# A change to a kernel

A Trainium2 kernel in raw Bass for eight cores. Each change is traced through the code before it is run; then its result is given, and at the end why.

## The inputs

From the reference program:

~~~python
D_MODEL = 1024
BATCH = 4
SEQ = 8192
DEPTH = 2
NORM_EPS = 1e-5
N_EVEN = (DEPTH + 1) // 2
N_ODD = DEPTH // 2
POOL_WINDOWS = (2, 4, 8, 16)
N_POOL_GROUPS = len(POOL_WINDOWS)
POOL_WIDTH = D_MODEL
POOL_GC = POOL_WIDTH // N_POOL_GROUPS
CONV_WIDTH = D_MODEL
CONV_K = 3
EVEN_WIDTH = POOL_WIDTH + CONV_WIDTH
EVEN_IN = POOL_WIDTH + 3 * CONV_WIDTH + EVEN_WIDTH
HEAD_DIM = 64
N_HEADS = D_MODEL // HEAD_DIM
N_KV_HEADS = 2
GROUP = N_HEADS // N_KV_HEADS
ATTN_WIDTH = N_HEADS * HEAD_DIM
KV_WIDTH = N_KV_HEADS * HEAD_DIM
ODD_IN = ATTN_WIDTH + 2 * KV_WIDTH + ATTN_WIDTH
WINDOW = 128
Q_BLOCK = 128
ROPE_THETA = 500000.0
ROT_DIMS = HEAD_DIM // 4
def setup_inputs(seed: int = 0) -> dict:
    key = jax.random.key(seed)
    ks = jax.random.split(key, 16)
    nrm = jax.random.normal
    f32 = jnp.float32
    x = nrm(ks[0], (BATCH, SEQ, D_MODEL), f32)
    positions = jnp.broadcast_to(jnp.arange(SEQ, dtype=jnp.int32), (BATCH, SEQ))
    norm_g = 1.0 + 0.02 * nrm(ks[1], (DEPTH, D_MODEL), f32)
    w_in_even = nrm(ks[2], (N_EVEN, D_MODEL, EVEN_IN), f32) * D_MODEL ** -0.5
    w_pool = nrm(ks[3], (N_EVEN, N_POOL_GROUPS, POOL_GC, POOL_GC), f32) * POOL_GC ** -0.5
    pool_scale = 1.0 + 0.02 * nrm(ks[4], (N_EVEN, POOL_WIDTH), f32)
    conv_w = nrm(ks[5], (N_EVEN, CONV_K, CONV_WIDTH), f32) * CONV_K ** -0.5
    w_out_even = nrm(ks[6], (N_EVEN, EVEN_WIDTH, D_MODEL), f32) * EVEN_WIDTH ** -0.5
    w_in_odd = nrm(ks[7], (N_ODD, D_MODEL, ODD_IN), f32) * D_MODEL ** -0.5
    b_in_odd = 0.02 * nrm(ks[8], (N_ODD, ODD_IN), f32)
    attn_sinks = nrm(ks[9], (N_ODD, N_HEADS), f32)
    w_out_odd = nrm(ks[10], (N_ODD, ATTN_WIDTH, D_MODEL), f32) * ATTN_WIDTH ** -0.5
    b_out_odd = 0.02 * nrm(ks[11], (N_ODD, D_MODEL), f32)
    final_norm_g = 1.0 + 0.02 * nrm(ks[12], (D_MODEL,), f32)
    return {"x": x, "positions": positions, "norm_g": norm_g,
            "w_in_even": w_in_even, "w_pool": w_pool, "pool_scale": pool_scale,
            "conv_w": conv_w, "w_out_even": w_out_even,
            "w_in_odd": w_in_odd, "b_in_odd": b_in_odd, "attn_sinks": attn_sinks,
            "w_out_odd": w_out_odd, "b_out_odd": b_out_odd,
            "final_norm_g": final_norm_g}
~~~

## The kernel

This version passes the check below. Parts that the changes do not touch are left out, as marked.

~~~python
from contextlib import ExitStack
import numpy as np
import concourse.bass as bass
import concourse.mybir as mybir
from concourse.bass_utils import run_bass_kernel_spmd
F32 = mybir.dt.float32
BF16 = mybir.dt.bfloat16
I32 = mybir.dt.int32
AF = mybir.ActivationFunctionType
ALU = mybir.AluOpType
AX = mybir.AxisListType
NCORES = 8
DM = 1024
TOK = 4096
HALO = 128
HIST = 16
TL = HALO + TOK
EPS = 1e-5
NEG = -1.0e9
TWO_PI = 6.283185307179586
C1 = 6.28125
C2 = TWO_PI - C1
PI_SAFE = 3.1415925
HALF_PI = 1.5707963267948966
TILE_BLOCKS = [list(range(4 * i, 4 * i + 4)) for i in range(7)] + [[28], [29, 30, 31, 32]]
NT0 = len(TILE_BLOCKS)
NB0 = 33
UNITS = [("B", j) for j in range(8)] + [("A", c) for c in range(8)]
KC_ORDER = list(range(8, 16)) + list(range(8))
NT1 = 8
NB1 = 32
C_G = 0
C_PS = 16
C_CW = 24
C_BK = 48
C_BQ = 49
C_BZ = 57
C_INVF = 65
C_NEG = 66
C_MHALF = 67
C_KV = 68
NCST = 70
R_BOUT = 0
R_FG = 1024
NROW = 2048
V_BV = 0
V_NSINK = 128
NVEC = 144
W1_K, W1_V, W1_Q, W1_Z, W1_O = 0, 1, 2, 10, 18
class Signal:
    def __init__(self, step=1):
        self.step = step
        self.at = {}
        self.sem = None
        self.n = 0
    def bind(self, sem):
        self.sem = sem
        self.n = 0
    def inc(self, key):
        self.n += self.step
        self.at[key] = self.n
        return self.sem, self.step
    def of(self, key):
        return self.sem, self.at.get(key, 1)
COMPUTE = (
    "mm",
    "sq", "ybf", "foldS", "uhist", "hhist", "ucp", "silz", "hcp", "v0s", "silg", "tsin", "kcp", "kad", "qcp", "zs", "pexp",
    "es", "fsq", "fsc",
    "ident", "ropd", "foldV", "whist", "chist", "yTd", "y1d", "scan", "pcor", "pool", "abig", "cu", "v1", "v2",
    "gz", "resid", "init1", "neg", "cmb", "mx", "nm", "den", "rcp", "nrm", "gate", "finV", "rt", "vd",
    "idf", "mtri", "rs0", "rs", "uhead", "utail", "wtail", "chead", "ctail", "bmul", "ka", "kb", "kr", "kcy", "qad",
    "dm", "pu", "pl", "fin",
)
DMAS = (
    ["cstd", "pcd", "vecd", "fgd", "posd", "xh"] + ["hb%d" % i for i in range(4)] + ["tb%d" % i for i in range(3)] + ["x%d" % i for i in range(8)]
    + ["wl%d" % i for i in range(15)] + ["hs%d" % i for i in range(8)] + ["ys%d" % i for i in range(2)]
    + ["yl%d" % i for i in range(8)] + ["nt%d" % i for i in range(2)] + ["tq%d" % i for i in range(2)] + ["tk%d" % i for i in range(2)]
    + ["qd%d" % i for i in range(8)] + ["qr%d" % i for i in range(3)]
    + ["xk%d" % i for i in range(2)] + ["pT%d" % i for i in range(2)]
)
def layer0_steps():
    steps = []
    first = TILE_BLOCKS[0]
    for pair in (first[:2], first[2:], ["h"]):
        for what in ("n0s", "n0y", "n0T"):
            steps += [(what, 0, b) for b in pair]
    late = []
    for i, blocks in enumerate(TILE_BLOCKS):
        nxt = TILE_BLOCKS[i + 1] if i + 1 < NT0 else []
        for k in range(len(UNITS)):
            steps.append(("unit", i, k))
            if late:
                steps += late.pop(0)
            if k == 9:
                steps += [("n0s", i + 1, b) for b in nxt[:2]]
            if k == 11:
                steps += [("n0y", i + 1, b) for b in nxt[:2]]
        rest = nxt[2:]
        steps += [("n0T", i + 1, b) for b in nxt[:2]]
        steps += [("n0s", i + 1, b) for b in rest]
        if not nxt:
            for st, b in enumerate(blocks):
                steps.append(("op", i, b))
                if st >= 1:
                    steps.append(("n1s", i, blocks[st - 1]))
                if st >= 2:
                    steps.append(("n1T", i, blocks[st - 2]))
                if st >= 1:
                    steps.append(("n1y", i, blocks[st - 1]))
            steps += [("n1s", i, blocks[-1]), ("n1T", i, blocks[-2]), ("n1y", i, blocks[-1]), ("n1T", i, blocks[-1])]
            break
        if len(blocks) == 4:
            steps.append(("op", i, blocks[0]))
            for r in rest:
                steps += [("n0y", i + 1, r), ("n0t", i + 1, r)]
            steps += [("op", i, blocks[1]), ("n1s", i, blocks[0]), ("op", i, blocks[2])]
            steps += [("n0g", i + 1, r) for r in rest]
            steps += [("n1s", i, blocks[1]), ("op", i, blocks[3])]
        else:
            steps += [("op", i, blocks[0]), ("n1s", i, blocks[0])]
            for r in rest:
                steps += [("n0y", i + 1, r), ("n0T", i + 1, r)]
        steps += [("n1y", i, blocks[0]), ("n1t", i, blocks[0])]
        late = [[] for _ in range(len(blocks) + 1)]
        for st, b in enumerate(blocks):
            if st >= 1:
                late[st - 1] += [("n1y", i, b), ("n1t", i, b)]
            if st >= 2:
                late[st - 2].append(("n1s", i, b))
            late[st + 1] = [("n1g", i, b), ("n1w", i, b)] + late[st + 1]
    return steps
def layer1_tensor_order():
    order = [("k", -1, 0), ("v", -1, 0)] + [("q", 0, j) for j in range(4)] + [("k", 0, 0)]
    order += [("q", 0, j) for j in range(4, 8)] + [("v", 0, 0)] + [("z", 0, c) for c in range(4)]
    def fills(n):
        t = n // 4 + 1
        if n % 2:
            t, c = ((n + 1) // 4, 0) if n % 4 == 3 else (n // 4, 4)
            steps = [("z", t, c + k) for k in range(4)]
        else:
            steps = [("v", t, 0)] if n % 4 else [("k", t, 0)]
            steps += [("q", t, 2 * (n % 4) + j) for j in range(4)]
        return steps if t < NT1 else []
    for n in range(NB1 + 1):
        b, c, d = n - 1, n - 2, n - 3
        fill = fills(n)
        if n % 2:
            period = [("sv", n, 0), ("pt", b, 0), ("op", d, 1), ("sv", n, 1), ("fill", 0, 0), ("pt", b, 1), ("fill", 0, 0),
                      ("fa", c, 0), ("fill", 0, 0), ("fill", 0, 0), ("sv", n, 2), ("op", c, 0), ("sv", n, 3)]
            period += fills(n + 1)[:1]
        else:
            period = [("sv", n, 0), ("pt", b, 0), ("op", d, 1), ("sv", n, 1), ("fill", 0, 0), ("fill", 0, 0), ("fa", c, 0),
                      ("sv", n, 2), ("pt", b, 1), ("fill", 0, 0), ("sv", n, 3), ("op", c, 0), ("fill", 0, 0)]
            if n == 0:
                period.insert(0, ("fill", 0, 0))
            else:
                fill = fill[1:]
            if n == NB1:
                period = [("sv", n, 0), ("pt", b, 0), ("op", d, 1), ("sv", n, 1), ("fa", c, 0), ("sv", n, 2), ("pt", b, 1),
                          ("sv", n, 3), ("sv", n + 1, 0), ("op", c, 0), ("sv", n + 1, 1), ("op", c, 1), ("fa", b, 0),
                          ("op", b, 0), ("op", b, 1)]
        for what, m, j in period:
            if what == "fill":
                order += [fill.pop(0)] if fill else []
            elif what in ("sv", "k", "v", "q", "z") or 0 <= m < NB1:
                order.append((what, m, j))
    return order
def values_of(n, j):
    m, y = (n - 2, j + 2) if j < 2 else (n - 1, j - 2)
    return (m, y) if 0 <= m < NB1 else None
STEP_US = {"sv": 0.75, "pt": 0.0, "fa": 0.5, "op": 1.95, "k": 1.75, "q": 1.75, "z": 1.75, "v": 1.85}
AFTER = {
    "k": [("ACT", "kc", 0.1), ("SP", "kx", 0.8), ("POOL", "kr", 5.0), ("ACT", "kd", 15.0), ("SP", "tk", 15.0)],
    "q": [("DVE", "rt", 0.1), ("ACT", "qc", 0.1), ("POOL", "qa", 1.7), ("SP", "qd", 1.5), ("SP", "tq", 3.0)],
    "v": [("DVE", "vd", 0.1)],
    "z": [("ACT", "zs", 0.1)],
    "sv": [("DVE", "sv", 0.1), ("ACT", "ex", 2.9), ("POOL", "dm", 2.6)],
    "pt": [("POOL", "pl", 0.1)],
    "fa": [("DVE", "ga", 0.1)],
    "op": [("DVE", "rs", 0.1), ("ACT", "fs", 1.2), ("POOL", "fr", 3.2), ("ACT", "fn", 8.0), ("POOL", "ff", 9.5),
           ("SP", "st", 12.5), ("SP", "hl", 15.5)],
}
def layer1_orders():
    orders = {"ACT": [], "DVE": [], "POOL": [], "SP": []}
    now = 0.0
    late = {}
    for no, (what, i, j) in enumerate(layer1_tensor_order()):
        if what == "sv":
            two = (i, j - 2) if j >= 2 else (i - 1, j + 2)
            if two in late and late[two][0] > now:
                orders["ACT"].append((now, -1, ("ex",) + two))
            elif two in late:
                orders["ACT"].append(late[two] + (("ex",) + two,))
        if what == "sv" and j == 0 and i < NB1:
            if i % 4 == 1:
                orders["POOL"].append((now, no, ("kcy", i // 4, 0)))
            if i % 4 == 2:
                orders["SP"].append((now, no, ("yl", i // 4 + 2, 0)))
            if i == 0:
                orders["POOL"].append((now, no, ("fg", 0, 0)))
                orders["SP"].append((now, no, ("hl", -1, 0)))
        now += STEP_US[what]
        if what == "sv" and j == 0 and 1 <= i <= NB1:
            orders["ACT"].append((now + 3.0, no, ("es", i - 1, 0)))
        if what == "sv" and j == 1:
            table = now + 3.0
        for eng, name, lag in AFTER[what]:
            if i == NB1 - 1 and name in ("fn", "ff"):
                if name == "ff" and j:
                    orders["DVE"].append((now + lag, no, ("ff", i, j)))
                continue
            if j == 0 and name in ("fs", "fr", "fn", "ff", "st", "hl"):
                continue
            if name == "dm" and (j != 3 or i >= NB1):
                continue
            if name == "ex":
                if i < NB1:
                    late[(i, j)] = (now + lag, no)
                    if j % 2:
                        orders["SP"].append((now + lag + 1.3, no, ("pt", i, j // 2)))
                continue
            if name == "rt" and j >= 2 or name == "qc" and j < 2 or name in ("qa", "tq") and j != 1 or name == "qd" and j == 0:
                continue
            when = now + (min(lag, 6.0) if i < 0 else lag)
            if name == "zs" and (i, j // 4) != (0, 0):
                when = max(when, table)
            orders[eng].append((when, no, (name, i, j)))
    return {eng: [step for _, _, step in sorted(steps)] for eng, steps in orders.items()}
def build():
    sig = {name: Signal() for name in COMPUTE}
    sig.update({name: Signal(16) for name in DMAS})
    bank_of = {}
    write_program(sig, bank_of)
    return write_program(sig, bank_of)
def custom_ap(ap, dims):
    return type(ap)(tensor=ap.tensor, offset=ap.offset, ap=dims)
def write_program(sig, bank_of):
    nc = bass.Bass("TRN2", target_bir_lowering=False)
    stack = ExitStack()
    for name, s in sig.items():
        s.bind(stack.enter_context(nc.semaphore("s_" + name)))
    mm = sig["mm"]
    def din(name, shape, dt=F32):
        return nc.dram_tensor(name, shape, dt, kind="ExternalInput").ap()
# ... lines 245 to 257 left out
    out_d = nc.dram_tensor("out", [TOK, DM], F32, kind="ExternalOutput").ap()
    h1_d = nc.dram_tensor("h1d", [TOK, DM], F32, kind="Internal").ap()
    y1_d = nc.dram_tensor("y1d", [NB0, 128, 1024], BF16, kind="Internal").ap()
    q_d = nc.dram_tensor("qd", [2, 128, 8, 512], BF16, kind="Internal").ap()
    tab_d = nc.dram_tensor("tabd", [24, TL], F32, kind="Internal").ap()
    def sbuf(where, name, shape, dt):
        return where.enter_context(nc.sbuf_tensor(name, shape, dt))
    cst = sbuf(stack, "cstt", [128, NCST], F32)
    identb = sbuf(stack, "identb", [128, 128], BF16)
    msk = sbuf(stack, "msk", [128, 128], F32)
    ss = sbuf(stack, "ss", [128, 2, NB0 + 1], F32)
    rstd = sbuf(stack, "rstd", [128, 2, NB0 + 1], F32)
    fss = sbuf(stack, "fss", [128, 32], F32)
    frs = sbuf(stack, "frs", [128, 32], F32)
# ... lines 272 to 279 left out
    SU = [sbuf(a0, "SU%d" % i, [128, 528], F32) for i in range(2)]
    SW = [sbuf(a0, "SW%d" % i, [128, 512], F32) for i in range(2)]
    SZ = [sbuf(a0, "SZ%d" % i, [128, 512], F32) for i in range(2)]
# ... lines 283 to 299 left out
    XP = sbuf(a1, "XP", [32, 512], F32)
# ... lines 301 to 305 left out
    P = sbuf(a1, "P", [128, 2, 2, 8, 128], BF16)
    PF = sbuf(a1, "PF", [128, 2, 8, 128], BF16)
    PU = sbuf(a1, "PU", [128, 2, 8, 128], BF16)
    PL = sbuf(a1, "PL", [128, 2, 8, 128], BF16)
# ... lines 310 to 317 left out
    ps = stack.enter_context(nc.psum_tensor("ps", [128, 8, 512], F32))
    def col(i):
        return cst[:, i:i + 1]
    def we_chunk(kind, idx, part):
        if kind == "B":
            return we[:, 4 * idx + part, :]
        return we[:, 32 + 8 * part + idx, :]
    def nblk(i):
        return len(TILE_BLOCKS[i])
    l0 = layer0_steps()
    l1 = layer1_orders()
    yslot = {}
    yprev = {}
    order = [(s[0][1], s[2]) for s in l0 if s[0] in ("n0y", "n1y")]
    squares = [(s[0][1], s[2]) for s in l0 if s[0] in ("n0s", "n1s")]
    by_dma = {(s[0][1], s[2]) for s in l0 if s[0] in ("n0t", "n1t")}
    for no, who in enumerate(order):
        yslot[who] = no % 2
        yprev[who] = order[no - 2] if no >= 2 else None
    hslot = {b: b % 8 for b in range(NB0)}
    hslot["h"] = 7
    def ncol(b):
        return NB0 if b == "h" else b
    def transposed(who):
        return sig["nt%d" % yslot[who]].of(who) if who in by_dma else mm.of(("nT",) + who)
    def unit_no(i, k):
        return i * len(UNITS) + k
    def unit_free(i, k):
        no = unit_no(i, k) - 2
        if no < 0:
            return []
        j, kk = divmod(no, len(UNITS))
        if UNITS[kk][0] == "B":
            return [("bmul", (j, kk)), ("ctail", (j, kk))]
        return [("abig", (j, kk)), ("utail", (j, kk)), ("wtail", (j, kk))]
    LAST0 = NT0 - 1
    last_unit = (LAST0, len(UNITS) - 1)
    block = stack.enter_context(nc.Block())
    def layer0_done(e):
        for b in range(25, 33):
            e.wait_ge(*sig["hs%d" % (b % 8)].of(b))
        e.wait_ge(*sig["ys1"].of(31))
        e.wait_ge(*sig["ys0"].of(32))
        e.wait_ge(*sig["ybf"].of(("1", 32)))
        e.wait_ge(*sig["bmul"].of((LAST0, 7)))
        e.wait_ge(*sig["abig"].of(last_unit))
        e.wait_ge(*sig["wtail"].of(last_unit))
    def table_rows(lo, rows, t0, n):
        return tab_d[lo:lo + rows, t0:t0 + n]
    @block.sync
    def _(e):
        e.dma_start(out=cst[:], in_=cst_d).then_inc(*sig["cstd"].inc(0))
        e.dma_start(out=SU[0][:, 0:264].bitcast(I32), in_=pos16).then_inc(*sig["posd"].inc(0))
        def load_x(b):
            if b != "h" and b >= 8:
                e.wait_ge(*sig["ybf"].of(("1", b - 8)))
                if b > 8:
                    e.wait_ge(*sig["hs%d" % (b % 8)].of(b - 8))
            if b == 7:
                e.wait_ge(*sig["ybf"].of(("0", "h")))
            e.dma_start(out=h[:, hslot[b], :], in_=x_ext[HIST + 128 * b:HIST + 128 * b + 128, :]).then_inc(
                *sig["x%d" % hslot[b]].inc(b))
        def tables_q(i):
            if i:
                e.wait_ge(*sig["rt"].of((i - 1, 1)))
            for g, lo in enumerate((0, 16)):
                src = table_rows(lo, 8, 128 + 512 * i, 512)
                e.dma_start(out=tq[:, g, :], in_=custom_ap(src, [[0, 16], [TL, 8], [1, 512]])).then_inc(
                    *sig["tq%d" % g].inc(i))
        def tables_k(i):
            t0, n = (0, 128) if i < 0 else (128 + 512 * i, 512)
            if i >= 0:
                e.wait_ge(*sig["kb"].of(i - 1))
            src = custom_ap(table_rows(0, 8, t0, n), [[0, 4], [TL, 8], [1, n]])
            e.dma_start(out=tk[:, 0, 0:n], in_=src).then_inc(*sig["tk0"].inc(i))
            for x in range(2):
                src = custom_ap(table_rows(8 + 8 * x, 8, t0, n), [[0, 2], [TL, 8], [1, n]])
                e.dma_start(out=tk[16 * x:16 * x + 16, 1, 0:n], in_=src).then_inc(*sig["tk1"].inc((i, x)))
        for b in TILE_BLOCKS[0]:
            load_x(b)
        e.dma_start(out=h[0:16, 7, :], in_=x_ext[0:16, :]).then_inc(*sig["xh"].inc(0))
        e.dma_start(out=pcorr[:], in_=pcorr_d).then_inc(*sig["pcd"].inc(0))
        for what, i, b in l0:
            if what == "unit" and b == 3 and i + 1 < NT0:
                if i == 0:
                    e.wait_ge(*mm.of(("gb", 0, 3)))
                for nb in TILE_BLOCKS[i + 1]:
                    load_x(nb)
            if what == "n1y" and b >= 1:
                e.wait_ge(*sig["resid"].of((0, b, 1)))
                e.dma_start(out=h1_d[128 * (b - 1):128 * b, :], in_=h[:, hslot[b], :]).then_inc(
                    *sig["hs%d" % hslot[b]].inc(b))
            if what in ("n0t", "n1t"):
                who = (what[1], b)
                e.wait_ge(*sig["ybf"].of(who))
                if what == "n0t":
                    e.wait_ge(*mm.of(("z", i - 1, len(UNITS) - 1)))
                    dst = yT[:, TILE_BLOCKS[i].index(b), :, :]
                else:
                    e.wait_ge(*(sig["ys%d" % (b % 2)].of(b - 2) if b >= 2 else mm.of(("fold", 3, 3))))
                    dst = y1s[:, b % 2, :].rearrange("p (k t) -> p k t", k=8)
                e.dma_start(out=dst, in_=ybuf[:, yslot[who], :], transpose=True).then_inc(*sig["nt%d" % yslot[who]].inc(who))
            if what in ("n1T", "n1w"):
                e.wait_ge(*sig["y1d"].of(b))
                e.dma_start(out=y1_d[b], in_=y1s[:, b % 2, :]).then_inc(*sig["ys%d" % (b % 2)].inc(b))
            if (what, i, b) == ("unit",) + last_unit:
# ... lines 424 to 427 left out
                for g in range(3):
                    e.wait_ge(*sig["tb%d" % g].of(0))
                tables_k(-1)
                tables_q(0)
                e.dma_start(out=vec[:], in_=vec_d).then_inc(*sig["vecd"].inc(0))
                for st in range(4):
                    e.wait_ge(*sig["ys%d" % ((1 + st) % 2)].of(1 + st))
                    e.dma_start(out=yL[:, 0, st, :, :].rearrange("p k t -> p (k t)"), in_=y1_d[1 + st]).then_inc(
                        *sig["yl%d" % st].inc(st))
        def load_yL(i):
            for st in range(4):
                b = 4 * i + st
                e.wait_ge(*sig["ys%d" % ((1 + b) % 2)].of(1 + b))
                e.dma_start(out=yL[:, i % 2, st, :, :].rearrange("p k t -> p (k t)"), in_=y1_d[1 + b]).then_inc(
                    *sig["yl%d" % (4 * (i % 2) + st)].inc(b))
        def load_h(n):
            if n >= 5:
                e.wait_ge(*sig["hs%d" % (n % 5)].of(("out", n - 5)))
            e.wait_ge(*sig["hb%d" % ((n + 1) % 4)].of(n + 1))
            e.dma_start(out=h1[:, n % 5, :], in_=h1_d[128 * n:128 * n + 128, :]).then_inc(*sig["x%d" % (n % 5)].inc(("1", n)))
        for what, i, j in l1["SP"]:
            if what == "tq" and i + 1 < NT1:
                tables_q(i + 1)
            if what == "tk" and i + 1 < NT1:
                tables_k(i + 1)
            if what == "yl" and i < NT1:
                e.wait_ge(*mm.of(("zl", i - 2, 7)))
                load_yL(i)
            if what == "hl":
                if i < 0:
                    layer0_done(e)
                    for n in range(5):
                        load_h(n)
                elif i + 5 < NB1:
                    load_h(i + 5)
            if what == "kx":
                n = 128 if i < 0 else 512
# ... lines 465 to 504 left out
    def _(e):
        emptied = {}
        count = [0]
        def claim(banks, key, *ends):
            for b in banks:
                for name, k in emptied.get(b, ()):
                    e.wait_ge(*sig[name].of(k))
            for b in banks:
                emptied[b] = ends
            bank_of[key] = banks[0]
            return banks[0]
        def ring():
            b = count[0] % 6
            count[0] += 1
            return [b]
        def proj(key, w, src, n, ends):
            b = claim(ring(), key, *ends)
            wk = w.rearrange("p (k n) -> p k n", k=8)
            for kc in range(8):
                r = e.matmul(out=ps[:, b, 0:n], lhsT=wk[:, kc, :], rhs=src(kc), start=kc == 0, stop=kc == 7)
            r.then_inc(*mm.inc(key))
        def transposes(key, ends, src, banks):
            b = claim(banks, key, *ends)
            p = ps[:, b, :].bitcast(BF16)
            for kc in range(8):
                r = e.transpose(out=p[:, kc * 128:(kc + 1) * 128], in_=src[:, kc * 128:(kc + 1) * 128], identity=identb[:])
            r.then_inc(*mm.inc(key))
        e.wait_ge(*sig["ident"].of(0))
        for what, i, b in l0:
            if what == "n0T" and b == "h":
                e.wait_ge(*sig["ybf"].of(("0", "h")))
                bk = claim(ring(), ("nT", "0", "h"), ("yTd", "h"))
# ... lines 537 to 540 left out
                r.then_inc(*mm.inc(("nT", "0", "h")))
            elif what in ("n0T", "n1T"):
                ly = what[1]
                e.wait_ge(*sig["ybf"].of((ly, b)))
                transposes(("nT", ly, b), [("yTd" if ly == "0" else "y1d", b)], ybuf[:, yslot[(ly, b)], :], ring())
            if what == "unit":
# ... lines 547 to 553 left out
                if i == 0:
# ... lines 555 to 577 left out
                    bk = claim(ring(), ("hist",) + u, ("chist" if kind == "B" else "uhist", u))
                    for o, (_, part) in enumerate(names):
                        w = we_chunk(kind, idx, part).rearrange("p (k n) -> p k n", k=8)
                        for kc in range(8):
# ... lines 582 to 586 left out
                else:
                    parts = [("u", [("ucp", u)]), ("z", [("silz", u)])]
                for part, (name, ends) in enumerate(parts):
                    proj((name,) + u, we_chunk(kind, idx, part), lambda kc: yT[:, 0:nb, kc, :], 128 * nb, ends)
            if what == "op":
                st = TILE_BLOCKS[i].index(b)
                for nh in range(2):
                    bk = claim(ring(), ("op", 0, b, nh), ("resid", (0, b, nh)))
                    for o, kc in enumerate(KC_ORDER):
                        if st == 0 and nh == 0:
                            e.wait_ge(*(sig["bmul"].of((i, kc - 8)) if kc >= 8 else sig["abig"].of((i, 8 + kc))))
# ... lines 598 to 604 left out
        def proj_bank():
            pj[0] += 1
            return [4 + pj[0] % 4]
        def proj1(key, w, src, n, ends):
            b = claim(proj_bank(), key, *ends)
            wk = w.rearrange("p (k n) -> p k n", k=8)
            for kc in range(8):
                r = e.matmul(out=ps[:, b, 0:n], lhsT=wk[:, kc, :], rhs=src(kc), start=kc == 0, stop=kc == 7)
            r.then_inc(*mm.inc(key))
        def y_tile(i):
            if i < 0:
                return lambda kc: yL[:, 1, 0, kc, :]
            return lambda kc: yL[:, i % 2, :, kc, :]
        arrived = set()
        for what, i, j in layer1_tensor_order():
            n = 128 if i < 0 else 512
            if what in "kqv" and i >= 0 and i not in arrived:
                arrived.add(i)
                for st in range(4):
                    e.wait_ge(*sig["yl%d" % (4 * (i % 2) + st)].of(4 * i + st))
# ... lines 625 to 695 left out
    def _(e):
        def act(out, in_, func, **kw):
            return e.activation(out=out, in_=in_, func=func, **kw)
        e.wait_ge(*sig["cstd"].of(0))
        e.wait_ge(*sig["ropd"].of("sin"))
        act(SU[0][:, 0:264], SW[0][:, 0:264], AF.Sin).then_inc(*sig["tsin"].inc("sin"))
# ... lines 702 to 708 left out
        for what, i, b in l0:
            if what in ("n0s", "n1s"):
# ... lines 711 to 715 left out
                elif b == "h":
                    e.wait_ge(*sig["xh"].of(0))
                else:
                    e.wait_ge(*sig["x%d" % hslot[b]].of(b))
# ... lines 720 to 733 left out
            if what == "unit":
# ... lines 735 to 738 left out
                if i == 0:
                    if b == 0:
                        for g in range(3):
                            e.wait_ge(*sig["tb%d" % g].of(0))
                    if b == 8:
                        for g in range(4):
# ... lines 745 to 751 left out
                    if kind == "B":
                        e.copy(out=hch[:, idx, :], in_=ps[:, hb, 30:32]).then_inc(*sig["hhist"].inc(u))
                    else:
                        act(ucar[:, idx, :], ps[:, hb, 0:16], AF.Copy, scale=col(C_PS + idx)).then_inc(*sig["uhist"].inc(u))
                for name, k in unit_free(i, b):
                    e.wait_ge(*sig[name].of(k))
# ... lines 758 to 770 left out
        for what, i, j in l1["ACT"]:
# ... lines 772 to 828 left out
    def _(e):
        def tt(out, a, b, op):
            return e.tensor_tensor(out=out, in0=a, in1=b, op=op)
        def stt(out, a, s, b, op0, op1):
            return e.scalar_tensor_tensor(out=out, in0=a, scalar=s, in1=b, op0=op0, op1=op1)
        e.wait_ge(*sig["idf"].of(1))
        e.tensor_copy(out=identb[:], in_=SW[1][:, 0:128]).then_inc(*sig["ident"].inc(0))
        e.wait_ge(*sig["mtri"].of("msk"))
        e.wait_ge(*sig["cstd"].of(0))
        e.wait_ge(*sig["posd"].of(0))
        step = [0]
        def mark(ins, key=None):
            step[0] += 1
            k = key or step[0]
            ins.then_inc(*sig["ropd"].inc(k))
            e.wait_ge(*sig["ropd"].of(k))
# ... lines 845 to 847 left out
        def wrap(r, key):
            mark(e.tensor_scalar(out=tmp, in0=r, scalar1=PI_SAFE, scalar2=-TWO_PI, op0=ALU.is_gt, op1=ALU.mult))
            mark(tt(r, r, tmp, ALU.add))
            mark(e.tensor_scalar(out=tmp, in0=r, scalar1=-PI_SAFE, scalar2=TWO_PI, op0=ALU.is_lt, op1=ALU.mult))
            mark(tt(r, r, tmp, ALU.add))
            mark(e.tensor_scalar(out=r, in0=r, scalar1=PI_SAFE, scalar2=-PI_SAFE, op0=ALU.min, op1=ALU.max), key)
# ... lines 854 to 860 left out
        for what, i, b in l0:
# ... lines 862 to 867 left out
            if what in ("n0T", "n1T"):
# ... lines 869 to 872 left out
                if b == "h":
                    tt(yTh[:], p[:, 0:128].rearrange("p (k t) -> p k t", k=8), g.to_broadcast([128, 8, 16]),
                       ALU.mult).then_inc(*sig["yTd"].inc("h"))
                    continue
                p = p.rearrange("p (k t) -> p k t", k=8)
                g = g.to_broadcast([128, 8, 128])
                if ly == "0":
                    if i:
                        e.wait_ge(*mm.of(("z", i - 1, len(UNITS) - 1)))
                    tt(yT[:, TILE_BLOCKS[i].index(b), :, :], p, g, ALU.mult).then_inc(*sig["yTd"].inc(b))
                else:
# ... lines 884 to 888 left out
            if what == "unit":
# ... lines 890 to 893 left out
                if i == 0:
                    if b == 0:
                        for g in range(3):
                            e.wait_ge(*sig["tb%d" % g].of(0))
                    if b == 8:
                        for g in range(4):
# ... lines 900 to 908 left out
                    else:
                        w = 2 << (idx // 2)
                        e.wait_ge(*sig["uhist"].of(u))
                        e.tensor_reduce(out=wcar[:, idx:idx + 1], in_=ucar[:, idx, 16 - w:16], axis=AX.X,
                                        op=ALU.add).then_inc(*sig["whist"].inc(u))
                for name, k in unit_free(i, b):
                    e.wait_ge(*sig[name].of(k))
                if kind == "A":
# ... lines 917 to 920 left out
                    e.tensor_tensor_scan(out=SW[s][:, 0:n], data0=SU[s][:, 16:16 + n], data1=SU[s][:, 16 - w:16 - w + n],
                                         initial=wcar[:, idx:idx + 1], op0=ALU.add, op1=ALU.subtract).then_inc(
                        *sig["scan"].inc(u))
                    e.wait_ge(*sig["scan"].of(u))
                    if i == 0:
                        if b == 8:
                            e.wait_ge(*sig["pcd"].of(0))
                        g = idx // 2
                        tt(SW[s][:, 128:144], SW[s][:, 128:144], pcorr[:, 16 * g:16 * g + 16], ALU.mult).then_inc(
# ... lines 930 to 939 left out
                else:
# ... lines 941 to 946 left out
                    e.wait_ge(*sig["chead"].of(u))
                    stt(SZ[s][:, 0:n], SU[s][:, 1:1 + n], col(C_CW + 8 + idx), SZ[s][:, 0:n], ALU.mult, ALU.add).then_inc(
                        *sig["v1"].inc(u))
                    e.wait_ge(*sig["v1"].of(u))
                    stt(SZ[s][:, 0:n], SU[s][:, 0:n], col(C_CW + idx), SZ[s][:, 0:n], ALU.mult, ALU.add).then_inc(
                        *sig["v2"].inc(u))
                    e.wait_ge(*sig["silg"].of(u))
                    e.wait_ge(*mm.of(("gb",) + u))
                    tt(SW[s][:, 0:n], ps[:, bank_of[("gb",) + u], 0:n], SW[s][:, 0:n], ALU.mult).then_inc(*sig["gz"].inc(u))
            if what == "op":
                for nh in range(2):
                    e.wait_ge(*mm.of(("op", 0, b, nh)))
                    e.wait_ge(*sig["ybf"].of(("0", b)))
                    hv = h[:, hslot[b], 512 * nh:512 * nh + 512]
                    tt(hv, ps[:, bank_of[("op", 0, b, nh)], :], hv, ALU.add).then_inc(*sig["resid"].inc((0, b, nh)))
        e.wait_ge(*mm.of(("op", 0, 32, 1)))
        e.memset(vaug[:, :, :, :, 64:65], 1.0).then_inc(*sig["init1"].inc("vo"))
        nsink = vec[:, V_NSINK:V_NSINK + 16]
        e.wait_ge(*sig["vecd"].of(0))
        e.tensor_scalar(out=nsink, in0=nsink, scalar1=-1.0, scalar2=None, op0=ALU.mult).then_inc(*sig["init1"].inc("ns"))
        e.wait_ge(*sig["init1"].of("ns"))
        for what, i, j in l1["DVE"]:
            if what == "rt":
                ba = bank_of[("ql", i, j)]
                e.wait_ge(*mm.of(("ql", i, j)))
                if j == 0:
                    for g in range(2):
                        e.wait_ge(*sig["tq%d" % g].of(i))
                    if i:
                        e.wait_ge(*sig["qad"].of((i - 1, 1)))
                stt(rt[:, 2 * j, :], ps[:, ba, :], col(C_BQ + j), tq[:, j, :], ALU.add, ALU.mult).then_inc(
                    *sig["rt"].inc((i, j, 0)))
                stt(rt[:, 2 * j + 1, :], ps[:, ba, :], col(C_BQ + j), tq[:, 1 - j, :], ALU.add, ALU.mult).then_inc(
                    *sig["rt"].inc((i, j)))
            if what == "vd":
# ... lines 982 to 990 left out
                tt(dst, ps[:, bank_of[("vl", i)], 0:128 * nb].rearrange("p (b k d) -> p b k d", b=nb, k=2),
                   vec[:, V_BV:V_BV + 128].rearrange("p (k d) -> p k d", k=2).unsqueeze(1).to_broadcast([128, nb, 2, 64]),
                   ALU.add).then_inc(*sig["vd"].inc(i))
            if what == "sv":
                val = values_of(i, j)
                if i < NB1:
# ... lines 997 to 1000 left out
                    if i == 0:
                        e.tensor_scalar(out=old, in0=old, scalar1=col(C_NEG), scalar2=None, op0=ALU.add).then_inc(
                            *sig["neg"].inc(j))
                        e.wait_ge(*sig["neg"].of(j))
                    e.copy_predicated(out=old, mask=msk[:].bitcast(I32).unsqueeze(1).unsqueeze(1).to_broadcast(
                        [128, 2, 2, 128]), data=new).then_inc(*sig["cmb"].inc((i, j)))
                if val:
# ... lines 1008 to 1013 left out
                    if m:
                        e.wait_ge(*sig["nrm"].of((m - 1, y)))
                    tt(sm.unsqueeze(2), pv[:, :, 64:65], es[:, m % 2, 4 * y:4 * y + 4].unsqueeze(2), ALU.add).then_inc(
                        *sig["den"].inc(val))
                if i < NB1:
# ... lines 1019 to 1024 left out
                if i < NB1:
# ... lines 1026 to 1028 left out
                    stt(nm[:, i % 2, 4 * j:4 * j + 4], mx, -0.125, nsink[:, 4 * j:4 * j + 4],
                        ALU.mult, ALU.min).then_inc(*sig["nm"].inc((i, j)))
                if val:
                    e.wait_ge(*sig["rcp"].of(val))
# ... lines 1033 to 1046 left out
            if what == "rs":
# ... lines 1048 to 1050 left out
                hv = h1[:, i % 5, 512 * j:512 * j + 512]
                tt(hv, ps[:, bank_of[("op", 1, i, j)], :], hv, ALU.add).then_inc(*sig["resid"].inc((1, i, j)))
            if what == "ff":
                e.wait_ge(*sig["rs"].of(("f", i)))
                e.wait_ge(*sig["fgd"].of(0))
                hv = h1[:, i % 5, :]
                stt(hv, hv, frs[:, i:i + 1], fgr[:], ALU.mult, ALU.mult).then_inc(*sig["finV"].inc(i))
    @block.gpsimd
    def _(e):
        def load(no, key, dst, src):
            e.dma_start(out=dst, in_=src).then_inc(*sig["wl%d" % no].inc(key))
        def four(t, lo):
            return t[:, lo:lo + 4, :].rearrange("p c n -> p (c n)")
        def load0(no):
            if no < 8:
                load(no, 0, four(we, 4 * no), wB[no])
            elif no < 10:
                load(no, 0, four(we, 32 + 4 * (no - 8)), wut[no - 8])
            elif no == 10:
                load(no, 0, y1s[:, :, :].rearrange("p a b -> p (a b)"), wpl)
            elif no < 13:
                load(no, 0, four(we, 40 + 4 * (no - 11)), wzA[no - 11])
            elif no < 17:
                q = (2, 3, 0, 1)[no - 13]
                load((13, 14, 0, 1)[q], "wo%d" % q, four(wo, 4 * q), woe[q])
        e.wait_ge(*sig["cstd"].of(0))
        e.memset(SW[1][:, 0:128], 0.0).then_inc(*sig["idf"].inc(0))
        e.wait_ge(*sig["idf"].of(0))
        e.affine_select(out=SW[1][:, 0:128], in_=SW[1][:, 0:128], pattern=[[-1, 128]], compare_op=ALU.not_equal, fill=1.0,
                        base=0, channel_multiplier=1).then_inc(*sig["idf"].inc(1))
        e.memset(msk[:], 1.0).then_inc(*sig["mtri"].inc("one"))
        e.wait_ge(*sig["mtri"].of("one"))
        e.affine_select(out=msk[:], in_=msk[:], pattern=[[-1, 128]], compare_op=ALU.is_ge, fill=0.0, base=0,
                        channel_multiplier=1).then_inc(*sig["mtri"].inc("msk"))
        def add_bias(b):
            e.wait_ge(*sig["hs%d" % hslot[b]].of(b))
            e.dma_start(out=h1_d[128 * (b - 1):128 * b, :], in_=rowc_d[:, R_BOUT:R_BOUT + 1024],
                        accum_op=ALU.add).then_inc(*sig["hb%d" % (b % 4)].inc(b))
        e.wait_ge(*sig["x0"].of(0))
        e.wait_ge(*sig["x1"].of(1))
        load0(0)
        load0(1)
        nload = [2]
        for what, i, b in l0:
            if what in ("n0s", "n1s"):
                ly = what[1]
                p = 16 if b == "h" else 128
                c = ncol(b)
                e.wait_ge(*sig["sq"].of((ly, b)))
                r = rstd[0:p, int(ly), c:c + 1]
                e.tensor_scalar(out=r, in0=ss[0:p, int(ly), c:c + 1], scalar1=EPS, scalar2=None, op0=ALU.add).then_inc(
                    *sig["rs0"].inc((ly, b)))
                e.wait_ge(*sig["rs0"].of((ly, b)))
                e.tensor_tensor(out=r, in0=r, in1=cst[0:p, C_MHALF:C_MHALF + 1], op=ALU.pow).then_inc(
                    *sig["rs"].inc((ly, b)))
            if what == "unit":
# ... lines 1107 to 1116 left out
                if i == 0 and b < 2:
                    for g in range(3):
                        e.wait_ge(*sig["tb%d" % g].of(0))
                if kind == "A":
                    e.wait_ge(*(sig["utail"].of((i - 1, b)) if i else sig["uhist"].of(u)))
# ... lines 1122 to 1132 left out
                    e.wait_ge(*sig["chead"].of(u))
                    e.wait_ge(*sig["cu"].of(u))
                    e.tensor_copy(out=ccar[:, idx, :], in_=SU[s][:, n:n + 2]).then_inc(*sig["ctail"].inc(u))
                    e.wait_ge(*sig["gz"].of(u))
                    if i and b == 0:
                        e.wait_ge(*mm.of(("op", 0, TILE_BLOCKS[i - 1][-1], 1)))
                    e.tensor_tensor(out=big[:, 8 + idx, 0:n], in0=SW[s][:, 0:n], in1=SZ[s][:, 0:n], op=ALU.mult).then_inc(
                        *sig["bmul"].inc(u))
                if i == LAST0 and 1 <= b <= 7:
                    e.wait_ge(*mm.of(("gb", LAST0, b - 1)))
                    if b <= 4:
                        load(b + 1, "w1", four(w1, 4 * (b - 1)), wio[:, 4096 * (b - 1):4096 * b])
                    elif b == 5:
                        e.dma_start(out=w1[:, 16:18, :].rearrange("p c n -> p (c n)"), in_=wio[:, 16384:18432]).then_inc(
                            *sig["wl6"].inc("w1"))
                    else:
                        load(b + 1, "w1", four(w1, W1_O + 4 * (b - 6)), woo[b - 6])
            if what in ("n1T", "n1w") and b >= 4:
                add_bias(b - 3)
        for b in range(30, 33):
            add_bias(b)
        for what, i, j in l1["POOL"]:
            if what == "kr":
                n = 128 if i < 0 else 512
                e.wait_ge(*sig["kcp"].of(i))
                e.wait_ge(*sig["tk0"].of(i))
                for x in range(2):
                    e.wait_ge(*sig["xk%d" % x].of(i))
                kr = Kc[0:32, 0:n]
                e.tensor_tensor(out=kr, in0=kr, in1=tk[:, 0, 0:n], op=ALU.mult).then_inc(*sig["ka"].inc(i))
                e.wait_ge(*sig["tk1"].of((i, 1)))
                e.tensor_tensor(out=XP[:, 0:n], in0=XP[:, 0:n], in1=tk[:, 1, 0:n], op=ALU.mult).then_inc(*sig["kb"].inc(i))
                e.wait_ge(*sig["kb"].of(i))
                e.tensor_tensor(out=kr, in0=kr, in1=XP[:, 0:n], op=ALU.add).then_inc(*sig["kr"].inc(i))
            if what == "kcy" and 0 <= i < NT1 - 1:
                e.wait_ge(*sig["kad"].of(i))
                e.wait_ge(*sig["vd"].of(i))
                if i >= 1:
                    e.wait_ge(*mm.of(("sc", 4 * (i - 1), 3)))
                    e.wait_ge(*mm.of(("pv", 4 * (i - 1), 3)))
                e.tensor_copy(out=Kbd[:, (i + 1) % 2, 0, :, :], in_=Kbd[:, i % 2, 4, :, :]).then_inc(*sig["kcy"].inc((i, 0)))
                e.tensor_copy(out=vaug[:, (i + 1) % 2, 0, :, :], in_=vaug[:, i % 2, 4, :, :]).then_inc(
                    *sig["kcy"].inc((i, 1)))
            if what == "qa":
                e.wait_ge(*sig["rt"].of((i, 1)))
                for p in range(2):
                    if i >= 1:
                        e.wait_ge(*sig["qd%d" % p].of(i - 1))
                    a, c = ((0, 2), (3, 1))[p]
                    e.tensor_tensor(out=qs[:, p, :], in0=rt[:, a, :], in1=rt[:, c, :],
                                    op=(ALU.subtract, ALU.add)[p]).then_inc(*sig["qad"].inc((i, p)))
            if what == "dm":
                e.wait_ge(*sig["nm"].of((i, 3)))
                if i >= 2:
                    e.wait_ge(*sig["es"].of(i - 2))
                e.tensor_tensor(out=dm[:, i % 2, :], in0=nm[:, i % 2, :], in1=vec[:, V_NSINK:V_NSINK + 16],
                                op=ALU.subtract).then_inc(*sig["dm"].inc(i))
            if what == "fg":
                layer0_done(e)
                e.dma_start(out=fgr[:], in_=rowc_d[:, R_FG:R_FG + 1024]).then_inc(*sig["fgd"].inc(0))
            if what == "pl":
                e.wait_ge(*sig["pT%d" % j].of(i))
                if i >= 1:
                    e.wait_ge(*mm.of(("pv", i - 1, 2 * j + 1)))
                e.affine_select(out=PU[:, j, :, :], in_=PF[:, j, :, :], pattern=[[0, 8], [-1, 128]], compare_op=ALU.is_gt,
                                fill=0.0, base=0, channel_multiplier=1).then_inc(*sig["pu"].inc((i, j)))
                e.affine_select(out=PL[:, j, :, :], in_=PF[:, j, :, :], pattern=[[0, 8], [1, 128]], compare_op=ALU.is_ge,
                                fill=0.0, base=0, channel_multiplier=-1).then_inc(*sig["pl"].inc((i, j)))
            if what == "fr":
                e.wait_ge(*sig["fsq"].of(i))
                e.tensor_scalar(out=frs[:, i:i + 1], in0=fss[:, i:i + 1], scalar1=EPS, scalar2=None, op0=ALU.add).then_inc(
                    *sig["rs0"].inc(("f", i)))
                e.wait_ge(*sig["rs0"].of(("f", i)))
                e.tensor_tensor(out=frs[:, i:i + 1], in0=frs[:, i:i + 1], in1=col(C_MHALF), op=ALU.pow).then_inc(
                    *sig["rs"].inc(("f", i)))
            if what == "ff":
                hv = h1[:, i % 5, :]
                e.wait_ge(*sig["fsc"].of(i))
                e.wait_ge(*sig["fgd"].of(0))
                e.tensor_tensor(out=hv, in0=hv, in1=fgr[:], op=ALU.mult).then_inc(*sig["fin"].inc(i))
    stack.close()
    return nc
def _blk(w, cols):
    sub = w[:, cols]
    return np.ascontiguousarray(sub.reshape(8, 128, len(cols)).transpose(1, 0, 2).reshape(128, 8 * len(cols)))
def prepare(inputs):
    f = np.float32
# ... lines 1220 to 1267 left out
    for core in range(NCORES):
# ... lines 1269 to 1285 left out
        in_maps.append({
            "x_ext": xe, "pos16": np.ascontiguousarray(np.tile(pe.reshape(16, TL // 16), (8, 1))),
# ... lines 1288 to 1293 left out
_CACHE = {}
def kernel(**inputs):
    if "nc" not in _CACHE:
        _CACHE["nc"] = build()
    in_maps = prepare(inputs)
    res = run_bass_kernel_spmd(_CACHE["nc"], in_maps, core_ids=list(range(NCORES)))
    out = np.empty((4, 8192, DM), np.float32)
    for c in range(NCORES):
        b, half = c // 2, c % 2
        out[b, half * TOK:(half + 1) * TOK] = res.results[c]["out"]
    return out
~~~

## The check

Each version is built for the chip and then run in the instruction-level simulator with its race detector on. The run must end, and the outputs must be finite and agree with the reference within bounds. A version can fail by a data race, a semaphore race, a deadlock, NaN or inf, wrong values, a read of memory that it has not written, or a refusal by the build. The simulator fills memory that was never written with NaN and refuses most reads of bytes that still belong to an earlier tile.

## Change 1, to the kernel above

~~~diff
--- before.py
+++ after.py
@@ -29,6 +29,7 @@
 KC_ORDER = list(range(8, 16)) + list(range(8))
 NT1 = 8
 NB1 = 32
+LATE_BIAS = 25
 C_G = 0
 C_PS = 16
 C_CW = 24
@@ -109,17 +110,30 @@
                     steps.append(("n1y", i, blocks[st - 1]))
             steps += [("n1s", i, blocks[-1]), ("n1T", i, blocks[-2]), ("n1y", i, blocks[-1]), ("n1T", i, blocks[-1])]
             break
-        if len(blocks) == 4:
-            steps.append(("op", i, blocks[0]))
-            for r in rest:
-                steps += [("n0y", i + 1, r), ("n0t", i + 1, r)]
-            steps += [("op", i, blocks[1]), ("n1s", i, blocks[0]), ("op", i, blocks[2])]
-            steps += [("n0g", i + 1, r) for r in rest]
-            steps += [("n1s", i, blocks[1]), ("op", i, blocks[3])]
-        else:
-            steps += [("op", i, blocks[0]), ("n1s", i, blocks[0])]
-            for r in rest:
-                steps += [("n0y", i + 1, r), ("n0T", i + 1, r)]
+        if len(blocks) != 4 or len(nxt) != 4:
+            rest_T = [("n0T", i + 1, b) for b in rest]
+            for st, b in enumerate(blocks):
+                steps.append(("op", i, b))
+                if st == 0:
+                    steps += [("n0y", i + 1, r) for r in rest]
+                if st >= 1:
+                    steps.append(("n1s", i, blocks[st - 1]))
+                if rest_T:
+                    steps.append(rest_T.pop(0))
+                if st >= 2:
+                    steps.append(("n1T", i, blocks[st - 2]))
+                if st >= 1:
+                    steps.append(("n1y", i, blocks[st - 1]))
+            steps += rest_T
+            late = [[("n1s", i, blocks[-1])] + ([("n1T", i, blocks[-2])] if len(blocks) > 1 else [])
+                    + [("n1y", i, blocks[-1])], [("n1T", i, blocks[-1])]]
+            continue
+        steps.append(("op", i, blocks[0]))
+        for r in rest:
+            steps += [("n0y", i + 1, r), ("n0t", i + 1, r)]
+        steps += [("op", i, blocks[1]), ("n1s", i, blocks[0]), ("op", i, blocks[2])]
+        steps += [("n0g", i + 1, r) for r in rest]
+        steps += [("n1s", i, blocks[1]), ("op", i, blocks[3])]
         steps += [("n1y", i, blocks[0]), ("n1t", i, blocks[0])]
         late = [[] for _ in range(len(blocks) + 1)]
         for st, b in enumerate(blocks):
@@ -130,8 +144,8 @@
             late[st + 1] = [("n1g", i, b), ("n1w", i, b)] + late[st + 1]
     return steps
 def layer1_tensor_order():
-    order = [("k", -1, 0), ("v", -1, 0)] + [("q", 0, j) for j in range(4)] + [("k", 0, 0)]
-    order += [("q", 0, j) for j in range(4, 8)] + [("v", 0, 0)] + [("z", 0, c) for c in range(4)]
+    order = [("k", -1, 0), ("v", -1, 0)] + [("q", 0, j) for j in range(6)] + [("k", 0, 0)]
+    order += [("q", 0, j) for j in range(6, 8)] + [("v", 0, 0)] + [("z", 0, c) for c in range(4)]
     def fills(n):
         t = n // 4 + 1
         if n % 2:
@@ -194,6 +208,8 @@
         if what == "sv" and j == 0 and i < NB1:
             if i % 4 == 1:
                 orders["POOL"].append((now, no, ("kcy", i // 4, 0)))
+            if 0 <= LATE_BIAS + i - 2 < NB0 and i >= 2:
+                orders["POOL"].append((now, no, ("ab", LATE_BIAS + i - 2, 0)))
             if i % 4 == 2:
                 orders["SP"].append((now, no, ("yl", i // 4 + 2, 0)))
             if i == 0:
@@ -221,7 +237,9 @@
                 continue
             if name == "rt" and j >= 2 or name == "qc" and j < 2 or name in ("qa", "tq") and j != 1 or name == "qd" and j == 0:
                 continue
-            when = now + (min(lag, 6.0) if i < 0 else lag)
+            when = now + (lag if i >= 0 else 11.5 if name == "kd" else min(lag, 6.0))
+            if name == "kd" and i == 0:
+                when = now + 10.0
             if name == "zs" and (i, j // 4) != (0, 0):
                 when = max(when, table)
             orders[eng].append((when, no, (name, i, j)))
@@ -1148,9 +1166,8 @@
                     else:
                         load(b + 1, "w1", four(w1, W1_O + 4 * (b - 6)), woo[b - 6])
             if what in ("n1T", "n1w") and b >= 4:
-                add_bias(b - 3)
-        for b in range(30, 33):
-            add_bias(b)
+                if b - 3 < LATE_BIAS:
+                    add_bias(b - 3)
         for what, i, j in l1["POOL"]:
             if what == "kr":
                 n = 128 if i < 0 else 512
@@ -1187,6 +1204,8 @@
                     e.wait_ge(*sig["es"].of(i - 2))
                 e.tensor_tensor(out=dm[:, i % 2, :], in0=nm[:, i % 2, :], in1=vec[:, V_NSINK:V_NSINK + 16],
                                 op=ALU.subtract).then_inc(*sig["dm"].inc(i))
+            if what == "ab":
+                add_bias(i)
             if what == "fg":
                 layer0_done(e)
                 e.dma_start(out=fgr[:], in_=rowc_d[:, R_FG:R_FG + 1024]).then_inc(*sig["fgd"].inc(0))
~~~

### Trace

1. Hunks in order.
 - `LATE_BIAS = 25`, a new constant.
 - `layer0_steps`: the branch `len(blocks) != 4 or len(nxt) != 4` is taken at i=6 (blocks 24..27, next [28]) and i=7 (block 28, next 29..32). It uses `n1T` on the tensor engine, not `n1t/n1g/n1w`. It touches `ybuf` slots, `y1s`, the PSUM ring of 6 banks, `nt`, `ys`, `y1d`.
 - `layer1_tensor_order`: six `q` before `k 0`, so banks 4..7 rotate differently.
 - `layer1_orders`: new POOL step `ab`; `kd` moves for i=-1 and i=0.
 - POOL: `add_bias` 25..32 moves from layer 0 and its tail into layer 1. It touches `hb`, `hs`, `h1_d`.

2. Is every block's layer-1 step issued once? Tile 6 gives `n0T 28, op 24, op 25, n1s 24, n1y 24, op 26, n1s 25, n1T 24, n1y 25, op 27, n1s 26, n1T 25, n1y 26`, with late lists `[n1s 27, n1T 26, n1y 27]` and `[n1T 27]`. Tile 7 gives `op 28, n0y 31, n0y 32, n0T 31, n0T 32`, with late `[n1s 28, n1y 28]`, `[n1T 28]`. In tile 7 `rest_T.pop(0)` takes 31 and `steps += rest_T` takes 32. `continue` keeps `late` for the next tile. Tile 8 keeps its own ending. Each block has one of each.

3. Can the two `ybuf` slots deadlock or be overwritten? `yprev` is the entry two places back, and `transposed` gives the wait. The order is 23(1), 28(0), 24, 25, 26, 27, then n0 29, 30, 31, 32, then 28(1).
 - n1y 25 needs nT of 0/28, issued before op 24.
 - n1y 26 needs nT 24, issued before n1y 25. n1y 27 needs nT 25, issued in tile 6.
 - n0y 29 and 30 at k=11 of tile 7 need nT 26 and 27, issued after units 0 and 1.
 - n0y 31 and 32 need nT 29 and 30, issued after the units. Having both before `n0T 31` is therefore safe: they occupy different slots.
 - n1y 28 needs nT of 0/31, and n1y 29 needs nT of 0/32, both earlier.
 Every wait points to an earlier step.

4. `y1s` and the SP queue: `what in ("n1T", "n1w")` waits `y1d(b)` and stores `y1s[:, b % 2, :]`. SP gets n1T 24 after n1y 24 and n1T 25 after n1y 25, so `ys` counts rise with b. DVE's `n1g 23` comes at unit 4 of tile 6, before `n1T 24`, so `y1d` also rises. The DVE wait before overwriting `y1s` is in lines 884 to 888, left out; the same branch already served blocks 29..32 directly after a DMA-transposed 28.

5. Loads of x: unit 3 of tile 7 loads 29..32 and waits `ybf ("1", 21..24)` and `hs` of 21..24. n1y 24 and its store sit in tile 6, before that. Tile 6 loads 28 after n1y 20 in tile 5. No cycle.

6. PSUM ring: the tensor, DVE and ACT engines walk one list, and `claim` waits only for consumers of earlier keys. For example, a bank held by nT 25 is freed by `y1d 25`, which needs at most `ys 23`, stored in tile 6. The extra transposes shift `count`, but `bank_of` is recomputed in the first of the two passes. It closes there.

7. Bias coverage: `n1T/n1w` with b=4..27 gives `add_bias` 1..24; `if b - 3 < LATE_BIAS` stops 25..29. The steps `ab` at sv i=2..9 give 25..32. At i=31 the number is 54, excluded by `< NB0`. Rows 25..32 are each biased once, and `hb0` is incremented for 4, 8, ..., 24, 28, 32 in rising order on the same issuing queue.

8. Can `load_h` run early or block for ever? `load_h(n)` waits `hb` of n+1. The first five need 1..5. `load_h(24)` follows `hl` 19, and `ab 25` is placed at sv 2. `add_bias` waits only for layer-0 `hs`. Accumulation and load of one row block are ordered by `hb`.

9. `hs` is now shared in time: `add_bias(32)` waits `hs0`, while output stores also increment `hs0..hs4`. Could another increment meet that wait? `fg` at sv 0 runs `layer0_done` on POOL, which waits `hs` of 25..32 before the first `ab`. The layer-0 increments have therefore been observed by POOL itself. Output store 0 needs the final scaling, whose POOL `ff` follows `fg`. Later increments only raise a value already reached.

10. The DMA page of the Trainium skill warns that two DMAs in flight on one semaphore can fill each other's count. Do `hb1` of 25 and 29 overlap? `ab 25` and `ab 29` are four sv periods apart, and nothing printed makes POOL wait for the first. The prior arrangement issued 28 and 32 closer still. `load_h(24)` comes at block 19, long after both were issued. A wait for 25 needs all of 1, 5, ..., 25; 29 could fill only for an unfinished 25. The printed code thus has a possible exposure, less tight than before, not a new one.

11. New layer-1 order, by the model times. k(-1) ends at 1.75, v 3.6, q0 5.35, q1 7.1, q2 8.85, q3 10.6, q4 12.35, q5 14.1, k0 15.85.
 - ACT: qc4 12.45, kd(-1) 13.25, qc5 14.2, kc(0) 15.95. The adder of K(-1) stays before Kc is overwritten.
 - POOL: kr(-1) 6.75, qa 8.8, kr(0) 20.85. SP: kx(-1) 2.55, tables_k(0) 7.75 waiting `kb(-1)`, kx(0) 16.65.
 - kd(0) is at 25.85; k(1) is the inserted fill and ends at 29.95, so kc(1) is at 30.05. sv 0 starts after that.
 - tables_k(1) at 30.85 waits `kb(0)`, produced by kr(0).

12. Banks 4..7: q2 reuses k(-1), q3 v(-1), q4 q0, q5 q1, k0 q2, q6 q3, q7 q4, v0 q5, z0 k0. The consumers are kc, vd, `rt`, `rt`, qc, qc, qc, qc, kc in queue order. kd(-1), ahead of qc5, waits on kr(-1), which needs only k(-1) work. No cycle.

13. Removed blocks: POOL no longer waits `hs` 25..32 before layer 1. kr writes `Kc` and `XP` only after ACT and SP filled them (`kcp`, `xk`). `qa` writes `qs` before `fg`, ordered by DVE's `rt`. Whether `qs` shares bytes with an `h` slot still being stored lies in the omitted allocation; DVE writes `rt` at this point without such a wait, so not all layer-1 tiles need it. `dm`, `PU`, `PL` follow `fg`.

14. The tile-8 weight loads into `w1` wait `gb`, not the removed `hs`. That ordering remains.

15. Weighing: no printed line shows a cycle, a doubled bias or an unordered access. The riskiest accesses are the late accumulating DMA into `h1_d`, closed by `e.wait_ge(*sig["hb%d" % ((n + 1) % 4)].of(n + 1))`, and POOL's first write of `qs`, whose placement is hidden. The forecast is a pass, with residual risk of a data race at `qs`.

Verdict before the run: it passes the check (chance of passing: 70 in 100).

### Result

The version failed with a semaphore race.

~~~text
SemaphoreRace: SP (I-1073) waits for semaphore $174 s_hb1 >= 112, which can be met by Pool (I-20589) (incremented it to 112) and also by Pool (I-20681) (incremented it to 128): on hardware the wait may pass after either.
~~~

## Trying a fix

Step 10 found it: `ab 25` raises s_hb1 to 112, `ab 29` to 128, and `load_h(24)` on SP waits for 112. Pool never waits for the first. A wait inside `add_bias` covers this pair and the same slip on `hb0`, `hb2` and `hb3`.

~~~diff
--- before.py
+++ after.py
@@ -1102,4 +1102,6 @@
                         channel_multiplier=1).then_inc(*sig["mtri"].inc("msk"))
         def add_bias(b):
+            if b > 4:
+                e.wait_ge(*sig["hb%d" % (b % 4)].of(b - 4))
             e.wait_ge(*sig["hs%d" % hslot[b]].of(b))
             e.dma_start(out=h1_d[128 * (b - 1):128 * b, :], in_=rowc_d[:, R_BOUT:R_BOUT + 1024],
~~~

Block 29's increments now follow a Pool wait for 112 on `hb1`, so they come after every increment that SP's wait counts. The other three semaphores gain the same order. Each new wait names a DMA that Pool issued earlier and that needs nothing later, so no cycle arises. Totals and space stay unchanged. A data race at `qs`, or one hidden by this message, remains possible but less likely than a pass. Chance of passing: 80 in 100.

The patched version passed the check.

The pass bears out that the missing order on the `hb` semaphores was the fault; the patched version was not run on a chip. The patch cures it: the wait stands before each bias add from block 5 on. It gives up overlap, since POOL now stops until the bias add four blocks back has landed, in layer 0 too. No run tested the late blocks' waits without the layer-0 ones, so the need for the latter is not proven.

## Why change 1 failed

The rule that decides the case: where DMAs raise a semaphore and a wait is not already met by increments that the waiting engine knows to have landed, an increment that the wait did not count, and that the engine does not already know to have landed, is safe only when it is ordered after the wait or after the increments that the wait counted. The Trainium skill's DMA page gives the practice: one semaphore per in-flight slot, since engine completions of a later DMA can fill an earlier one's count.

In the passing kernel every bias add preceded the `fgd` load on POOL's queue. POOL `ff` waits for `fgd`, and `load_h(24)` follows through `out` 19, whose store is in left-out lines. Likely this wait let the checker take the bias adds as finished; no run tested that. Now `ab` follows `fg`, and `fgd` says nothing about the late blocks.

On a chip an early pass would read `h1_d` without its bias. The wait comes over a dozen periods after 25, so actual harm is unclear (not run).

The trace in hindsight. Step 10 went wrong. It found the right semaphore, pair and rule, then closed with "a possible exposure, less tight than before, not a new one". It took four sv periods as a substitute for a wait, and took the passing kernel's sharing as protection without asking what ordered it.

Step 7's "in rising order on the same issuing queue" is issue order, not completion. Step 8's "ordered by `hb`" holds only if the count names its DMA. Step 15's "no printed line shows ... an unordered access" contradicts step 10, and its residual risk at `qs` was not what the run reported; the patched version passed with that access as it was. Its claim that the late accumulating DMA is "closed by" the `hb` wait in `load_h` is false too: that is the wait the message names.

To carry over. When DMAs that share a rotating semaphore are moved, list each semaphore's increments and ask, for every wait, what orders each increment that it does not count after the wait or after the increments that it counts. Distance in time does not answer that.
